# A change to a kernel

A Trainium2 kernel in Tile. Each change is traced through the code before it is run; then its result is given, and at the end why.

## The inputs

From the reference program:

~~~python
D_MODEL = 1024
BATCH = 1
SEQ = 1024
DEPTH = 2
N_MIXERS = 2
CONV_WIDTH = 31
HGRN_HEADS = 8
HGRN_KEY_DIM = D_MODEL // HGRN_HEADS
HGRN_VAL_DIM = D_MODEL // HGRN_HEADS
CHUNK = 64
N_GROUPS = 4
EXPERTS_PER_GROUP = 8
N_EXPERTS = N_GROUPS * EXPERTS_PER_GROUP
TOP_K_INNER = 2
D_EXPERT = 512
MOE_BLOCK = 128
NORM_EPS = 1e-6
kernel_name = 'hybrid_conformer_hgrn2_hmoe'
_drawn_inputs = setup_inputs
def setup_inputs(seed: int = 0) -> dict:
    key = jax.random.key(seed)
    keys = iter(jax.random.split(key, 32))
    n_conv = (DEPTH + 1) // 2
    n_hgrn = DEPTH // 2
    D = D_MODEL
    def nrm(shape, scale):
        return jax.random.normal(next(keys), shape, jnp.float32) * scale
    def gain(shape):
        return 1.0 + nrm(shape, 0.02)
    return {
        'x': nrm((BATCH, SEQ, D), 1.0),
        'conv_norm_w': gain((n_conv, D)),
        'conv_pw1_w': nrm((n_conv, D, 2 * D), D ** -0.5),
        'conv_pw1_b': nrm((n_conv, 2 * D), 0.02),
        'conv_dw_w': nrm((n_conv, CONV_WIDTH, D), CONV_WIDTH ** -0.5),
        'conv_dw_b': nrm((n_conv, D), 0.02),
        'conv_ln_g': gain((n_conv, D)),
        'conv_ln_b': nrm((n_conv, D), 0.02),
        'conv_pw2_w': nrm((n_conv, D, D), D ** -0.5),
        'conv_pw2_b': nrm((n_conv, D), 0.02),
        'hgrn_norm_w': gain((n_hgrn, D)),
        'hgrn_w_in': nrm((n_hgrn, D, 4 * D), D ** -0.5),
        'hgrn_gnorm_w': gain((n_hgrn, HGRN_VAL_DIM)),
        'hgrn_w_out': nrm((n_hgrn, D, D), D ** -0.5),
        'lower_bounds': nrm((DEPTH, D), 0.5),
        'ffn_norm_w': gain((DEPTH, D)),
        'router_grp_w': nrm((DEPTH, D, N_GROUPS), D ** -0.5),
        'router_grp_b': nrm((DEPTH, N_GROUPS), 0.01),
        'router_exp_w': nrm((DEPTH, D, N_GROUPS, EXPERTS_PER_GROUP), D ** -0.5),
        'router_exp_b': nrm((DEPTH, N_GROUPS, EXPERTS_PER_GROUP), 0.01),
        'moe_w_gate': nrm((DEPTH, N_EXPERTS, D, D_EXPERT), D ** -0.5),
        'moe_w_up': nrm((DEPTH, N_EXPERTS, D, D_EXPERT), D ** -0.5),
        'moe_w_down': nrm((DEPTH, N_EXPERTS, D_EXPERT, D), D_EXPERT ** -0.5),
        'final_norm_w': gain((D,)),
    }
def setup_inputs(seed=0):
    import zlib
    import numpy as np
    out = dict(_drawn_inputs(seed))
    spreads = {}
    factors = {'hgrn_gnorm_w': 3.299, 'router_grp_b': 5.076, 'router_exp_b': 3.058, 'final_norm_w': 2.904}
    for name, (base, spread) in spreads.items():
        noise = np.random.default_rng([zlib.crc32(name.encode()), seed]).standard_normal(out[name].shape)
        drawn = base * np.exp(spread * noise) if base else spread * noise
        out[name] = __import__('jax').numpy.asarray(drawn.astype(out[name].dtype))
    for name, factor in factors.items():
        out[name] = (out[name] * factor).astype(out[name].dtype)
    return out
~~~

## The kernel

This version passes the check below. Parts that the changes do not touch are left out, as marked.

~~~python
from contextlib import ExitStack
import concourse.bass as bass
import concourse.tile as tile
from concourse import mybir
from concourse._compat import with_exitstack
F32 = mybir.dt.float32
F32R = mybir.dt.float32r
BF = mybir.dt.bfloat16
I32 = mybir.dt.int32
U8 = mybir.dt.uint8
AF = mybir.ActivationFunctionType
OP = mybir.AluOpType
# ... lines 13 to 16 left out
T = 1024
D = 1024
P = 128
NT = T // P
KD = D // P
NE = 32
# ... lines 23 to 30 left out
NRING = 4
WB = 4
LEAD = 3
# ... lines 34 to 40 stand in the diff
LAST = (4, 0, 5, 1, 6, 2, 3, 7)
WOPL = (2, 3)
XRB = 3
# ... lines 44 to 50 left out
XNB = (2, 1)
YSB = (3, 2)
WIDE = 2 * (T + 32)
# ... lines 54 to 60 stand in the diff
NRING2 = (0, 3)
PAIRS = 7 * NE
NOV = 16
LISTED = (1, 0)
FMIN = 1e-8
CONV_PL = (0, 3)
# ... lines 67 to 73 left out
def trunk(ctx, tc, x, conv_norm_w, conv_pw1_w, conv_pw1_b, conv_dw_w, conv_dw_b, conv_ln_g, conv_ln_b,
# ... lines 75 to 82 left out
    ring = ctx.enter_context(tc.tile_pool(name="ring", bufs=NRING))
    const = ctx.enter_context(tc.tile_pool(name="const", bufs=1))
    dram = ctx.enter_context(tc.tile_pool(name="dram", bufs=1, space=DRAM))
    def pool_of(name, bufs, space=None):
        kw = {} if space is None else {"space": space}
        return tc.tile_pool(name=name, bufs=bufs, reuse_waits="tile", **kw)
    def apool(name, bufs, space=None, side=None):
        kw = {}
        if space is not None:
            kw["space"] = space
# ... lines 93 to 103 stand in the diff
    oD1 = dram.tile([T, R1 * P], F32, name="oD1")
    xD = [dram.tile([T, D], F32, name=f"xD{i}") for i in range(2)]
    yD = [dram.tile([2 * T, D], F32, name=f"yD{i}") for i in range(2)]
    ovD = [dram.tile([P, 2], I32, name=f"ovD{i}") for i in range(2)]
    ident = const.tile([P, P], F32, name="ident")
    upper = const.tile([P, P], BF, name="upper")
# ... lines 110 to 112 left out
    nc.vector.tensor_scalar(ident, jp, 0.0, None, op0=OP.is_equal)
    nc.vector.tensor_scalar(upper, jp, 0.0, None, op0=OP.is_gt)
    ones = const.tile([P, P], BF, name="ones")
    nc.vector.memset(ones, 1.0)
    iota_r = const.tile([P, P], F32, name="iota_r")
    nc.gpsimd.iota(iota_r, pattern=[[1, P]], base=0, channel_multiplier=0,
# ... lines 119 to 144 left out
    epst, one = ends[:, 0:1], ends[:, 1:2]
    nc.vector.memset(epst, EPS)
    nc.scalar.activation(one, epst, AF.Sqrt)
# ... lines 148 to 154 stand in the diff
        nc.sync.dma_start(rw[:, :, 4:36], router_exp_w[l].rearrange("(k p) g e -> p k (g e)", p=P))
        nc.sync.dma_start(rb[:, 0:4], bcast(router_grp_b[l], 4))
        nc.sync.dma_start(rb[:, 4:36], bcast(router_exp_b[l].rearrange("g e -> (g e)"), 32))
# ... lines 158 to 163 stand in the diff
             "cum": const.tile([P, NE], BF, name="ohc"),
             "small": const.tile([P, 16, NT], F32, name="small"),
             "rank": const.tile([P, 2, NT], F32, name="rank"),
             "rows": const.tile([P, NE], F32, name="rows"),
             "yidx": const.tile([P, NE], I32, name="yidx"), "tidx": const.tile([P, NE], I32, name="tidx"),
             "tiles": [], "groups": GROUPS[l], "l": l,
             "most": max(b - a for a, b in zip((0,) + GROUPS[l], GROUPS[l]))}
        return r
    def mixer_consts(t1, t2, t3, t4, lp):
# ... lines 173 to 190 left out
        for b, sh in ((8, 3), (16, 4), (32, 5)):
            nc.vector.tensor_scalar(m0, pI, sh, None, op0=OP.arith_shift_right)
            nc.vector.tensor_scalar(m1, tI, sh, None, op0=OP.arith_shift_right)
            if b == 8:
                nc.vector.tensor_tensor(m2, m0, m1, op=OP.is_equal)
                nc.vector.tensor_tensor(m3, tI, pI, op=OP.is_ge)
                nc.vector.tensor_tensor(msk[0], m2, m3, op=OP.mult)
            nc.vector.tensor_scalar(m2, m0, 1, None, op0=OP.bitwise_xor)
            nc.vector.tensor_tensor(m2, m2, m1, op=OP.is_equal)
            nc.vector.tensor_tensor(m3, m1, m0, op=OP.is_gt)
            nc.vector.tensor_tensor(msk[b], m2, m3, op=OP.mult)
    def split_half(pool, raw, i):
        hi = pool.tile([P, 1024], F32R, name="wh", bufs=WB)
        lo = pool.tile([P, 1024], F32R, name="wl", bufs=WB)
        r = raw[:, i * 1024:(i + 1) * 1024]
        nc.scalar.activation(hi, r, AF.Copy)
        nc.vector.tensor_tensor(lo, r, hi, op=OP.subtract)
        return hi, lo
    def split(pool, raw):
        for i in range(2):
            yield split_half(pool, raw, i)
    class InOrder:
        def __init__(self):
            self.last = {}
        def __enter__(self):
            self.at = nc.cur_bb
            self.n = len(self.at.bb.instructions)
        def __exit__(self, *_):
            assert nc.cur_bb is self.at
            for i in self.at.bb.instructions[self.n:]:
                if i.engine in (ET.PE, ET.DVE, ET.Activation):
                    if i.engine in self.last:
                        tc.add_manual_dep(i, self.last[i.engine], mybir.DependencyInfo(
                            mybir.DependencyClass.NoSync, mybir.DependencyReason.DATA), reason="in order")
                    self.last[i.engine] = i.name
    def split2(pool, raw, name, eng):
        hi = pool.tile([P, 2048], F32R, name=name + "h")
        lo = pool.tile([P, 2048], F32R, name=name + "l")
        nc.scalar.activation(hi, raw, AF.Copy)
        eng.tensor_tensor(lo, raw, hi, op=OP.subtract)
        return hi, lo
    def split_psum(hi, lo, ps):
        turned[1] = nc.scalar.activation(hi, ps, AF.Copy)
        turned[2] = nc.vector.tensor_tensor(lo, ps, hi, op=OP.subtract)
# ... lines 235 to 249 left out
    def norm(pool, src, wbc, dst=None, scale=False):
        if dst is None:
            dst = pool.tile([P, D], F32, name="xn")
        ss = pool.tile([P, 4], F32, name="ss")
        nc.scalar.activation(dst, src, AF.Square, accum_out=ss[:, 0:1])
# ... lines 255 to 262 left out
    turned = [None, None, None]
    def transpose_n(pp, src, c0, n=4, tag="tp", every=None):
        t = pp.tile([P, 512], F32, name=tag, **({"bufs": 2} if tag == "sc" else {}))
# ... lines 266 to 269 left out
    def rows_T(pp, src, hi, lo, cs, nb=KD, tag="tp", every=None):
# ... lines 271 to 274 left out
    def rows_mm(ps, sh, sl, w2, ks, i0=0, i1=None):
        last = len(ks) - 1
        for i, k in list(enumerate(ks))[i0:i1]:
            wh, wl = w2[k // 2]
# ... lines 279 to 299 left out
            nc.tensor.matmul(lg[:36, :P], router["rw"][:, k, :], xt[:, k * P:(k + 1) * P],
                             start=(k == 0), stop=(k == KD - 1))
# ... lines 302 to 304 left out
        i = len(router["tiles"])
        router["tiles"].append(j)
# ... lines 307 to 312 left out
    def route(pool, router, i0, i1, ps):
# ... lines 314 to 345 left out
        tb = ps[:, P:P + NE]
# ... lines 347 to 358 left out
                j = router["tiles"][i0 + i]
# ... lines 360 to 364 left out
        at = [(i, s) for i in range(n) for s in range(2)]
# ... lines 366 to 389 left out
    def mixer_out(pool, pp, l, router, items, w2, fw, ppo=None, more=None):
# ... lines 391 to 393 left out
        for i, (j, _, ks) in enumerate(items):
# ... lines 395 to 405 left out
            r = tail_a(pool, router, l, j, ps, res, fw)
            done = (j, res, r)
        tail_b(pool, pp, router, l, *done)
# ... lines 409 to 431 left out
            return w[bass.ds(e, 1), :, cs].rearrange("e p x -> (e p) x")
        return w[l, e].rearrange("(p k) f -> p (k f)", p=P)[:, cs]
# ... lines 434 to 440 stand in the diff
            else:
                ring2 = slots[-1]
            mp = held.enter_context(pool_of(f"moe{l}", 2))
            pp = held.enter_context(pool_of(f"moeps{l}", 2, PSUM))
            over = ring2
            scat = []
            slots = [p for s in slots for p in ([ring2] * NRING2[l] if s is None else [s])]
            blocks = moe_blocks(l)
            nb = NE + LISTED[l]
            lg, st, ohs, small, rank, yidx, tidx, listed = (
                router[k] for k in ("lg", "st", "ohs", "small", "rank", "yidx", "tidx", "listed"))
            gates = mp.tile([P, NE], F32, name="gates", bufs=1)
            gp = mp.tile([P, 2, NT, 3], BF, name="gp", bufs=1)
            xgs = [mp.tile([P, D], F32, name=f"xg{i}", bufs=1) for i in range(2)]
            for t in xgs:
                nc.gpsimd.memset(t, 0.0)
            order = {key: i for i, key in enumerate(moe_chunks(l))}
            early = dict(zip(order, raws))
            g4 = lg[:, :, 0:4]
            gm, m1, m2 = small[:, 0], small[:, 1], small[:, 2]
            def rows_of(tbv, n, yi, ti, pool):
# ... lines 462 to 464 left out
                nc.vector.tensor_scalar(f[:, 2], f[:, 1], 0.0, pcol[:, 2:3], op0=OP.is_equal, op1=OP.mult)
# ... lines 466 to 508 left out
            qv = mp.tile([P, 2, NT, 6], BF, name="qv", bufs=1)
# ... lines 510 to 514 left out
            def list_rest():
# ... lines 516 to 526 left out
                while sh < PAIRS:
                    dst = cum[:, i]
# ... lines 529 to 549 left out
                    for i, j in enumerate(router["tiles"]):
                        nc.gpsimd.tensor_copy(qv[:, :, i, 1], slotbase[:, :, j])
                nc.vector.tensor_copy(qv[:, :, :, 2:5], gp)
                for s in range(2):
                    t = rp.tile([P, NT, NE], F32, name="rk")
                    nc.vector.tensor_tensor(t, st[:, s], iota_r[:, None, :NE].to_broadcast([P, NT, NE]), op=OP.mult)
# ... lines 556 to 562 left out
            def scatter(y, idx):
# ... lines 564 to 566 left out
                for o in scat:
                    tc.declare_no_dep(s.ins, o.ins, reason="rows of other places")
                scat.append(s)
            def x_T(xg, xt=None, b=None):
                xh, xl = xt or (mp.tile([P, KD, P], F32R, name="xh"), mp.tile([P, KD, P], F32R, name="xl"))
                for b in (0, 1) if b is None else (b,):
# ... lines 573 to 575 left out
            def mm_half(ps, xt, w, kk):
                xh, xl = xt
                wh, wl = (t.rearrange("p (k f) -> p k f", k=2) for t in w)
                for k in range(2):
                    for x_, w_ in ((xh, wh), (xh, wl), (xl, wh)):
                        done = nc.tensor.matmul(ps, x_[:, kk + k], w_[:, k], start=(kk + k == 0 and x_ is xh and w_ is wh),
                                                stop=(kk + k == KD - 1 and x_ is xl))
                return done
            def mm_in(ps, xt, raw, c):
                for z, w in enumerate(split(mp, raw)):
                    done = mm_half(ps, xt, w, 4 * c + 2 * z)
                return done
            def h_T(pg, pu, name="hh"):
                h = mp.tile([P, FE], F32, name=name, bufs=HB)
                nc.scalar.activation(h, pg, AF.Silu)
                nc.vector.tensor_tensor(h, pu, h, op=OP.mult)
                return h
            def h_T2(h):
                hh = mp.tile([P, KF, P], F32R, name="hth", bufs=HB)
                hl = mp.tile([P, KF, P], F32R, name="htl", bufs=HB)
# ... lines 596 to 598 left out
            def mm_down_half(pd, ht, w, kk):
                hh, hl = ht
                wh, wl = w
                for n in range(2):
                    ns = slice(n * 512, (n + 1) * 512)
                    nc.tensor.matmul(pd[:, ns], hh[:, kk], wh[:, ns], start=(kk == 0), stop=False)
                    nc.tensor.matmul(pd[:, ns], hh[:, kk], wl[:, ns], start=False, stop=False)
                    turned[0] = nc.tensor.matmul(pd[:, ns], hl[:, kk], wh[:, ns], start=False, stop=(kk == KF - 1))
            def mm_down(pd, ht, raw, c):
                for z, w in enumerate(split(mp, raw)):
                    mm_down_half(pd, ht, w, 2 * c + z)
            def finish(pd, gate, idx):
                y = mp.tile([P, D], F32, name="y", bufs=YSB[l])
                nc.scalar.activation(y, pd, AF.Copy, scale=gate)
                scatter(y, idx)
            def entry(i, tag):
                ob = mp.tile([P, 2], I32, name="ob" + tag, bufs=1)
                src = bass.AP(tensor=ovD[l].tensor, offset=ovD[l].offset, ap=[[2, P], [1, 2]])
                nc.sync.dma_start(ob, src[bass.ds(i, 1), :].to_broadcast([P, 2]))
                ev = nc.values_load(ob[0:1, 1:2], engines=[ET.SP], min_val=0, max_val=NE - 1)
                obf = mp.tile([P, 1], F32, name="obf", bufs=1)
                nc.vector.tensor_copy(obf, ob[:, 0:1])
                rel = mp.tile([P, 2, NT], F32, name="rel", bufs=1)
# ... lines 622 to 631 stand in the diff
                og = mp.tile([P, 1], F32, name="og" + tag, bufs=1)
                rows_of(tb, 1, oy, ot, rp)
                sum3(og, tb[:, 2:5], 1, rp)
                return ev, ot, oy, og
            first = {}
            def get(key):
                if key in early:
                    return early.pop(key)
                pool = slots[order[key] % len(slots)]
                e = first["e"][0] if key[0] == NE else key[0]
                return load_w(moe_src(l, e, *key[1:]), pool)
            def cols(e):
                if e < NE:
                    return tidx[:, e:e + 1], yidx[:, e:e + 1], gates[:, e:e + 1]
                return first["e"][1][:, 0:1], first["e"][2][:, 0:1], first["e"][3][:, 0:1]
            xt, hs, pgs, pus, pds = {}, {}, {}, {}, {}
            inorder = InOrder()
            seq = moe_halves(l)
            raw_of, ready = {}, {}
            def prepare(n):
                if n >= len(seq):
                    return
                i, part, c, z = seq[n]
                key = (blocks[i], part, c)
                if z == 0:
                    raw_of[key] = get(key)
                with inorder:
# ... lines 659 to 664 stand in the diff
            nvt = mp.tile([P, 1], I32, name="nvt", bufs=1)
            nc.vector.tensor_tensor(past, cnt[:, None, :].to_broadcast([P, 7, NE]),
                                    slotbase[:, 0, 1:8, None].to_broadcast([P, 7, NE]), op=OP.is_gt)
# ... lines 668 to 670 left out
            with tc.If(nv > nb - NE):
                rp = apool(f"routex{l}", 1)
                gate_table(None)
                rp.release()
                rp = apool(f"restx{l}", 1)
                list_rest()
                with tc.For_i(nb - NE, nv, 1) as it:
                    ev, ot, oy, og = entry(it, "b")
                    oxg = mp.tile([P, D], F32, name="y", bufs=YSB[l])
                    nc.gpsimd.memset(oxg, 0.0)
                    gather(oxg, ot[:, 0:1])
# ... lines 682 to 684 left out
                    for c in range(2):
                        mm_in(opg, oxt, load_w(moe_src(l, ev, 'g', c), over), c)
                    for c in range(2):
                        mm_in(opu, oxt, load_w(moe_src(l, ev, 'u', c), over), c)
                    oht = h_T2(h_T(opg, opu))
                    opd = pp.tile([P, D], F32, name="pd", bufs=3 - PGB)
                    for c in range(2):
                        mm_down(opd, oht, load_w(moe_src(l, ev, 'd', c), over), c)
                    finish(opd, og, oy[:, 0:1])
# ... lines 694 to 701 stand in the diff
            if KEEPL[l]:
                y = mp.tile([P, D], F32, name="y", bufs=YSB[l])
                nc.gpsimd.memset(y, 0.0)
                scatter(y, cols(NE - 1)[1])
            def turn_h(i):
                with inorder:
                    hs[i] = h_T2(hs[i])
            def gate_h(i):
                with inorder:
                    nc.vector.tensor_tensor(hs[i], pus.pop(i), hs[i], op=OP.mult)
            for n, (i, part, c, z) in enumerate(seq):
                if KEEPL[l] and i == nb - 1 and part == 'd':
                    break
                prepare(n + LEAD)
                e = blocks[i]
                s_ = ('g', 'u', 'd').index(part) * 4 + 2 * c + z
                with inorder:
                    if part == 'g':
                        if s_ == 0:
                            pgs[i] = pp.tile([P, FE], F32, name="pg", bufs=PGB)
                        done = mm_half(pgs[i], xt[i], ready.pop(n), 4 * c + 2 * z)
                    elif part == 'u':
                        if s_ == 4:
                            pus[i] = pp.tile([P, FE], F32, name="pu", bufs=PGB)
                        mm_half(pus[i], xt[i], ready.pop(n), 4 * c + 2 * z)
                    else:
                        if s_ == 8:
                            pds[i] = pp.tile([P, D], F32, name="pd", bufs=3 - PGB)
                        mm_down_half(pds[i], hs[i], ready.pop(n), 2 * c + z)
# ... lines 731 to 738 left out
                if i == 1 and s_ == 3:
                    gate_table(done.ins)
                    rp.release()
                    rp = apool(f"rest{l}", 1)
                if s_ == (1 if KEEPL[l] and i == nb - 1 else 2) and i:
                    turn_h(i - 1)
                if s_ == 4:
                    hs[i] = mp.tile([P, FE], F32, name="hh", bufs=HB)
                    with inorder:
                        nc.scalar.activation(hs[i], pgs.pop(i), AF.Silu)
                if s_ in (5, 6) and i + 1 < nb:
                    with inorder:
# ... lines 751 to 755 left out
                if KEEPL[l] and s_ == 11 and i == nb - 2:
                    with inorder:
# ... lines 758 to 760 left out
                if s_ == 11 or (i == 0 and s_ == 7):
# ... lines 762 to 764 left out
                    if i == 4 and l == 0:
                        mixer_consts(rp.tile([P, 2, 7, NE], F32, name="act").rearrange("p a b e -> p (a b e)"),
                                     rp.tile([P, 2, PAIRS], F32, name="cum").rearrange("p a b -> p (a b)"),
# ... lines 768 to 773 stand in the diff
                e = blocks[-1]
                gate_h(nb - 1)
                turn_h(nb - 1)
                for m in range(n + LEAD, len(seq)):
                    prepare(m)
                ends = range(n, len(seq))
            else:
                for i in (nb - 2, nb - 1):
                    if i in pds:
                        with inorder:
                            finish(pds.pop(i), cols(blocks[i])[2], cols(blocks[i])[1])
            left = after(mp)
            if KEEPL[l]:
                pd = pp.tile([P, D], F32, name="pd", bufs=3 - PGB)
                with inorder:
                    for m in ends:
                        _, _, c, z = seq[m]
                        mm_down_half(pd, hs[nb - 1], ready.pop(m), 2 * c + z)
                yh, yl = ((kept or mp).tile([P, KD, P], F32R, name=nm).rearrange("p k f -> p (k f)") for nm in ("xh", "xl"))
                moved = nc.scalar.activation(yh, pd, AF.Copy, scale=cols(e)[2])
                nc.vector.scalar_tensor_tensor(yl, pd, cols(e)[2], yh, op0=OP.mult, op1=OP.subtract)
                t = mp.tile([P, 1], F32, name="obf", bufs=1)
                with tc.issue_after(moved.ins):
                    nc.scalar.activation(t, epst, AF.Sqrt)
                if last:
                    with tc.issue_after(turned[0].ins):
                        last(mp, pp, left, yh, yl, ring2)
            rp.release()
            return left + (yh, yl)
    def places_of(pool, l, tidx):
        place = pool.tile([P, NT, P], F32R, name="place" if l == 0 else "xh")
        rel = pool.tile([P, NT], F32, name="rel", bufs=1)
        nc.vector.tensor_tensor(rel, tidx[:, NE - 1:NE].to_broadcast([P, NT]), slotbase[:, 0], op=OP.subtract)
        nc.vector.tensor_tensor(place, iota_r[:, None, :].to_broadcast([P, NT, P]),
                                rel[:, :, None].to_broadcast([P, NT, P]), op=OP.is_equal)
        return place
    def with_last(ps, j, h, place, yh, yl):
        for n in range(2):
            ns = slice(n * 512, (n + 1) * 512)
            o = ps[n] if isinstance(ps, list) else ps[:, ns]
            if h is not None:
                nc.tensor.matmul(o, ident, h[:, ns], start=True, stop=False)
            nc.tensor.matmul(o, place[:, j], yh[:, ns], start=(h is None), stop=False)
# ... lines 817 to 819 left out
    x8 = x2.rearrange("(m r) d -> r m d", r=NT)
    Q = P + 4
    HD = D // 2
# ... lines 823 to 830 stand in the diff
        ct = [t.rearrange("p (j d) -> p j d", j=NT // 2) for t in scr]
        vecs = co_pool.tile([P, 40], F32, name="vecs")
        dwT = co_pool.tile([P, KD, CW], F32, name="dwT")
        dwb = co_pool.tile([P, HD], F32, name="dwb")
        low = [ring4.tile([P, WIDE], F32, name="wraw") for i in range(2)]
        res = {c: low[0][:, i * T:(i + 1) * T] for i, c in enumerate(CONV_PL)}
        us = {c: low[1][:, i * (32 + T):(i + 1) * (32 + T)] for i, c in enumerate(CONV_DVE)}
        axp = tc.alloc_tile_pool(name="a1x", bufs=1, side="right")
        with tc.tile_pool(name="a1", bufs=2) as ap, tc.tile_pool(name="a1ps", bufs=2, space=PSUM) as pp:
            xh = axp.tile([P, KD, T], F32R, name="xh")
            xl = axp.tile([P, KD, T], F32R, name="xl")
            slots = [t[:, :D] for t in us.values()] + [res[c] for c in CONV_PL] + [scr[i // 2][:, i % 2 * D:(i % 2 + 1) * D] for i in range(4)]
            nw, zfs, dr, xns, xrs = slots[0], slots[1], slots[-1][:CW], slots[2:4], slots[4:]
            vr = ap.tile([40, P], F32, name="vr", bufs=1)
            nc.scalar.dma_start(nw, bcast(conv_norm_w[0], D))
            for i in range(2):
                t = ring.tile([P, 2048], F32, name="wraw")
                xrs += [t[:, :D], t[:, D:]]
            raws = {}
            def in_weights(c, z):
                raws[z] = load_w(pw1[:, :, z * D + c // 2 * 256:z * D + c // 2 * 256 + 256])
# ... lines 852 to 912 left out
            last, built = {}, {}
# ... lines 914 to 926 left out
            def conv_tensor(c, rh, rl):
                i = CONV_PE.index(c)
                for g in range(4):
                    wc = []
                    for z, nm in ((zh, "wch"), (zl, "wcl")):
                        w = ap.tile([P, NK, 32], F32R, name="wc", bufs=3)
                        on_pl = z is zh and (c in HI_PL or g in HI_G)
                        built[c, g] = (nc.gpsimd if on_pl else nc.vector).tensor_tensor(
                            w, m32[:, None, :].to_broadcast([P, NK, 32]), z[:, i, g, :, None].to_broadcast([P, NK, 32]),
                            op=OP.mult)
                        wc.append(w)
# ... lines 938 to 940 left out
                    for n, (r_, w_, d) in enumerate([(r_, wc[0], d) for d in range(10) for r_ in (rh, rl)] +
# ... lines 942 to 947 left out
                    if g % 2:
                        o0 = c * P + (g - 1) * 32 - HD
                        for b in range(2):
                            nc.vector.tensor_tensor(
                                ct[b][:, :, o0:o0 + 64].rearrange("p j (g c) -> p g j c", g=2), pc[:, :, 4 * b:4 * b + 4],
                                dwb[:, o0:o0 + 64].rearrange("p (g c) -> p g c", g=2)[:, :, None, :]
                                .to_broadcast([P, 2, NT // 2, 32]), op=OP.add)
# ... lines 955 to 961 left out
                        nc.tensor.transpose(t[:, a], by_token(c, 4 * b + a), ident)
                    nc.scalar.activation(ct[b][:, :, c * P - HD:c * P - HD + P], t, AF.Copy)
# ... lines 964 to 970 stand in the diff
                if c in CONV_PE:
                    u = ap.tile([P, 4, 2, Q], F32, name="u8", bufs=1)
# ... lines 973 to 980 left out
                for z in (1, 0):
                    rv = raws[z].rearrange("p (k c) -> p k c", k=KD)[:, :, (c % 2) * P:(c % 2) * P + P]
                    wh = ap.tile([P, KD, P], F32R, name="wh")
                    wl = ap.tile([P, KD, P], F32R, name="wl")
                    nc.scalar.activation(wh, rv, AF.Copy)
                    (nc.gpsimd if n == 0 else nc.vector).tensor_tensor(wl, rv, wh, op=OP.subtract)
                    w2[z] = wh, wl
                for z, hf in ((1, 0), (0, 0), (1, 1), (0, 1)) if n == 0 else ((1, 0), (1, 1), (0, 0), (0, 1)):
                        wh, wl = w2[z]
                        pa = pp.tile([P, 512], F32, name="pa", bufs=3)
                        for k in range(KD):
                            for w_, x_ in ((wh, xh), (wh, xl), (wl, xh)):
                                nc.tensor.matmul(pa, w_[:, k], x_[:, k, hf * 512:(hf + 1) * 512],
                                                 start=(k == 0 and w_ is wh and x_ is xh),
                                                 stop=(k == KD - 1 and w_ is wl))
                        pa, uh = pa.rearrange("p (r m) -> p r m", r=4), uv[hf]
                        if z:
                            nc.scalar.activation(uh, pa, AF.Sigmoid, bias=vecs[:, 8 + c:9 + c])
# ... lines 999 to 1013 left out
            wp = tc.alloc_tile_pool(name="a2w", bufs=1, side="right", reuse_waits="tile")
# ... lines 1015 to 1019 left out
        with tc.tile_pool(name="a2", bufs=2, reuse_waits="tile") as ap, \
                pool_of("a2po", 2, PSUM) as ppo, pool_of("a2ps", 4 - LGB - RTB[0], PSUM) as pp:
            w2 = []
            for q in range(4):
                raw = load_w(pw2[:, 2 * q:2 * q + 2, :])
                hi = wp.tile([P, 2048], F32R, name=f"w2{q}h")
                lo = wp.tile([P, 2048], F32R, name=f"w2{q}l")
                eng, dep = W2LO[q]
# ... lines 1028 to 1036 left out
            raws = first_chunks(0, SLOT0[:NRING])
            def prep(j):
# ... lines 1039 to 1059 left out
                for b in range(2):
                    t = transpose_n(pp, n, 4 * b)
                    for a in range(4):
                        c = 4 * b + a
                        nc.scalar.activation(s[:, c], t[:, a * P:(a + 1) * P], AF.Silu,
# ... lines 1065 to 1069 left out
                xr = ap.tile([P, D], F32, name="xr", bufs=XRB)
# ... lines 1071 to 1073 left out
            mixer_out(ap, pp, 0, router, [(j, prep, range(KD)) for j in range(NT)], w2, fw, ppo,
                      lambda: raws.extend(first_chunks(0, SLOT0[NRING:], NRING)))
        wp.release()
    w_in = hgrn_w_in[0].rearrange("(k p) c -> p k c", p=P)
    w_out = hgrn_w_out[0].rearrange("(k p) c -> p k c", p=P)
    def in_chunk(hp, z):
        return load_w(w_in[:, :, z * D + hp * 256:z * D + hp * 256 + 256])
    def fetch(pool):
        held = []
        for i in range(NT // 2):
            t = pool.tile([P, 2048], F32, name="wraw")
            for q in range(2):
# ... lines 1086 to 1106 stand in the diff
    xl = xp.tile([P, KD, T], F32R, name="xl")
    bw = apool("b1w", 1)
    with pool_of("b2ps", 1, PSUM) as pp:
        with tc.tile_pool(name="b0", bufs=2, side="right", reuse_waits="tile") as b0:
# ... lines 1111 to 1124 stand in the diff
                    ns = slice(n * 512, (n + 1) * 512)
                    nc.vector.tensor_tensor(h[:, ns], ps[n], y0[:, ns], op=OP.add)
# ... lines 1127 to 1138 stand in the diff
            def head_out(hd):
                p_ = hq[hd % 2]
                return p_.tile([P, T], F32, name="q"), p_.tile([P, T], F32, name="f"), p_.tile([P, NT, 2, P], F32, name="vg")
            first_out = head_out(0)
            def w_T(raw, hi):
                rv = raw.rearrange("p (k c) -> p k c", k=KD)[:, :, hi * P:(hi + 1) * P]
                wh = bw.tile([P, KD, P], F32R, name="wqh", bufs=2)
                wl = bw.tile([P, KD, P], F32R, name="wql", bufs=2)
                nc.scalar.activation(wh, rv, AF.Copy)
                nc.vector.tensor_tensor(wl, rv, wh, op=OP.subtract)
                return wh, wl
            def proj_T(dst, w, hf, func):
                wh, wl = w
                hs_ = slice(hf * 512, (hf + 1) * 512)
                pa = pp.tile([P, 512], F32, name="pa", bufs=2)
                for k in range(KD):
                    for w_, x_ in ((wh, xh), (wh, xl), (wl, xh)):
                        nc.tensor.matmul(pa, w_[:, k], x_[:, k, hs_],
                                         start=(k == 0 and w_ is wh and x_ is xh),
                                         stop=(k == KD - 1 and w_ is wl))
                nc.scalar.activation(dst[:, hs_], pa, func)
            def w_rows(ri, rg, hi):
                wh = bi.tile([P, KD, 2, P], F32R, name="wih")
                wl = bi.tile([P, KD, 2, P], F32R, name="wil")
                for z, raw in enumerate((ri, rg)):
                    rv = raw.rearrange("p (k c) -> p k c", k=KD)[:, :, hi * P:(hi + 1) * P]
                    nc.scalar.activation(wh[:, :, z], rv, AF.Copy)
                    nc.vector.tensor_tensor(wl[:, :, z], rv, wh[:, :, z], op=OP.subtract)
                return wh, wl
            def proj_rows(dst, w, js_):
                wh, wl = w
                for j in js_:
                    js = slice(j * P, (j + 1) * P)
                    pa = pp.tile([P, 512], F32, name="pa", bufs=2)
                    for k in range(KD):
                        for x_, w_ in ((xh, wh), (xh, wl), (xl, wh)):
                            nc.tensor.matmul(pa[:, :256], x_[:, k, js], w_[:, k].rearrange("p z c -> p (z c)"),
                                             start=(k == 0 and w_ is wh and x_ is xh),
# ... lines 1177 to 1196 stand in the diff
                kk = hp_.tile([P, T], F32, name="kk")
                pr = hp_.tile([P, T], F32, name="pr")
                sx = hp_.tile([P, T], F32, name="sx")
                nc.vector.tensor_scalar(f, f, lbv[:, 1, hd:hd + 1], lbv[:, 0, hd:hd + 1], op0=OP.mult, op1=OP.add)
                nc.vector.tensor_scalar(pr, f, FMIN, None, op0=OP.max)
                nc.scalar.activation(kk, f, AF.Identity, bias=one, scale=-1.0)
                nc.gpsimd.tensor_tensor(g, g, gnw[:, None, :].to_broadcast([P, NT, P]), op=OP.mult)
# ... lines 1204 to 1211 left out
                nc.vector.tensor_tensor(s4[:, :, 0, :], s4[:, :, 0, :],
                                        p4[:, :, 1, 1:2].to_broadcast([P, NB, 2]), op=OP.mult)
                nc.vector.tensor_tensor(p4[:, :, 1, :], p4[:, :, 1, :],
                                        p4[:, :, 0, 1:2].to_broadcast([P, NB, 2]), op=OP.mult)
# ... lines 1216 to 1233 left out
                CH, HT = NT // 2, T // 2
# ... lines 1235 to 1272 left out
                while b < P:
                    n = HT // (2 * b)
                    tall = tt[:, cur, :T // b].rearrange("p (n h) -> p n h", h=2)
                    for hf in range(2):
                        hs_ = slice(hf * HT, (hf + 1) * HT)
# ... lines 1278 to 1319 left out
                for c4 in range(2):
# ... lines 1321 to 1327 left out
                    pos.append(po)
                nc.vector.tensor_scalar(vv, vv, 1.0 / P, EPS, op0=OP.mult, op1=OP.add)
                rs = rsqrt_small(hp_, vv, NT)
                for c in range(NT):
                    nc.scalar.activation(o[:, c], pos[c // 4][:, c % 4], AF.Copy, scale=rs[:, c:c + 1])
                nc.vector.tensor_tensor(o, o, g, op=OP.mult)
# ... lines 1334 to 1347 stand in the diff
            hq[0].release()
            keep = apool("keep1a", NR1 // 2)
            wp = apool("c2w", 1)
            w2 = []
            for q in range(4):
                raw = load_w(w_out[:, 2 * q:2 * q + 2, :])
                hi, lo = split2(wp, raw, f"w2{q}", nc.gpsimd if q in WOPL else nc.vector)
                w2.append((hi.rearrange("p (k d) -> p k d", k=2), lo.rearrange("p (k d) -> p k d", k=2)))
            cp = apool("c1", 1)
            oq = apool("c1o", 1)
            os_ = [o6]
            held, orows, pair = [], [], [None]
            def rows_of_heads(j, pool, pp):
                r = slice(j * P, (j + 1) * P)
                orow = cp.tile([P, R1 * P], F32, name="orow")
                orows.append(nc.sync.dma_start(orow, oD1[r, :]))
                if j % 2 == 0:
                    pair[0] = pool.tile([P, 2048], F32, name="wraw")
                res = pair[0][:, j % 2 * D:(j % 2 + 1) * D]
                held.append(res)
                with tc.issue_after(orows[-1].ins):
# ... lines 1369 to 1397 left out
    slots = [ring] * NRING + [ring2] * R21 + [None]
    with pool_of("c2", 2) as ap, pool_of("c2ps", 4 - LGB - RTB[1], PSUM) as pp:
        fw = wide(ap, ffn_norm_w[1], "fw")
        with tc.issue_after(orows[FC].ins):
            raws = first_chunks(1, slots[:NRING + R21])
# ... lines 1403 to 1420 left out
    def ahead(mp):
# ... lines 1422 to 1424 left out
        ys = [(ring, ring2)[FSLOT[j]].tile([P, 2048], F32, name="wraw") for j in range(YFIRST)]
# ... lines 1426 to 1428 left out
    def final(mp, pp, left, yh, yl, ring2x):
        ys, place, fw = left
        for j in range(len(ys), NT):
            ys.append(ring2x.tile([P, 2048], F32, name="wraw"))
# ... lines 1433 to 1436 left out
        for j in range(NT):
            y0, y1 = ys[j][:, :D], ys[j][:, D:]
# ... lines 1439 to 1456 left out
def kernel(**inputs):
# ... lines 1458 to 1464 left out
    for name in _INS:
        a = _np.ascontiguousarray(inputs[name])
        arrays[f"in_{name}_dram"] = a
        args.append(nc.dram_tensor(f"in_{name}_dram", a.shape, _mybir.dt.from_np(a.dtype), kind="ExternalInput").ap())
    for i, (shape, dtype) in enumerate(_OUTS):
        dt = _mybir.dt.from_np(_np.dtype(dtype))
        args.append(nc.dram_tensor(f"out_{i}_dram", shape, dt, kind="ExternalOutput").ap())
# ... lines 1472 to 1476 left out
~~~

## The check

Each version is built for the chip and then run in the instruction-level simulator with its race detector on. The run must end, and the outputs must be finite and agree with the reference within bounds. A version can fail by a data race, a semaphore race, a deadlock, NaN or inf, wrong values, a read of memory that it has not written, or a refusal by the build. The simulator fills memory that was never written with NaN and refuses most reads of bytes that still belong to an earlier tile. Tile gives a tile its slot at its first write; tiles of one tag take their slots in the order in which the code first writes them, while other ready work may be reordered; a deadlock over slots is found when the kernel is built. The race detector takes semaphore waits and drains, with what follows from them, as order. Queue order serves between TensorE's matmuls and transposes, except in the row-tile case below; on another engine it does not order a compute instruction's write after an earlier compute instruction's read, whatever the distance. It also counts as data races, when nothing orders them, two engines on one PSUM bank and 32-partition quadrant, reads included; two matmuls from different row tiles of one tiling mode into one bank and quadrant; and two Pool instructions in which different Q7 cores both read or both write the same 16 partitions, the cores being counted from each operand's start partition. A wait on an engine's compute instruction covers its earlier compute instructions. Most reads of SBUF or PSUM bytes last written under another tensor's name are refused, padding included.

## Change 1, to the kernel above

~~~diff
--- before.py
+++ after.py
@@ -34,7 +34,6 @@
 HB = 1
 PGB = 1
 OB = (1, 1)
-YB = 4
 FC = 2
 NPRE = 2
 NR1 = 4
@@ -54,7 +53,6 @@
 RTB = (False, True)
 RPRI = (0, 300)
 WAT = (4, 6)
-YDVE = (0,)
 KEEPL = (True, True)
 FSLOT = (0, 0, 1, 1, 1, 0, 0, 2)
 YFIRST = 7
@@ -93,11 +91,11 @@
         if side is not None:
             kw["side"] = side
         return tc.alloc_tile_pool(name=name, bufs=bufs, reuse_waits="tile", **kw)
-    wides = [None]
+    wides, loads = [None], [None]
     def load_w(ap3, pool=None):
         t = (pool or ring).tile([P, WIDE if pool is wides[0] else 2048], F32, name="wraw")[:, :2048]
         v = t if len(ap3.shape) == 2 else t.rearrange("p (a b) -> p a b", a=ap3.shape[1])
-        nc.sync.dma_start(v, ap3)
+        loads[0] = nc.sync.dma_start(v, ap3)
         return t
     hD = dram.tile([T, D], F32, name="hD")
     rD = dram.tile([T, D], F32, name="rD")
@@ -148,7 +146,7 @@
     lbv = const.tile([P, 2, KD], F32, name="lbv")
     nc.vector.memset(one, 1.0)
     msk = {b: const.tile([P, P], U8, name=f"m{b}") for b in (0, 8, 16, 32)}
-    def load_router(l):
+    def router_weights(l):
         rw = const.tile([P, KD, 36], F32, name="rw")
         rb = const.tile([P, 36], F32, name="rb")
         nc.sync.dma_start(rw[:, :, 0:4], router_grp_w[l].rearrange("(k p) g -> p k g", p=P))
@@ -158,6 +156,8 @@
         fcol = const.tile([P, KD], F32, name="fcol")
         nc.sync.dma_start(fcol, ffn_norm_w[l].rearrange("(k p) -> p k", p=P))
         nc.vector.tensor_tensor(rw, rw, fcol[:, :, None].to_broadcast([P, KD, 36]), op=OP.mult)
+        return rw, rb
+    def load_router(l, rw, rb):
         r = {"rw": rw, "rb": rb, "lg": const.tile([P, NT, 36], F32, name="lgall"),
              "st": const.tile([P, 2, NT, NE], BF, name="est"),
              "ohs": const.tile([P, NT, NE], BF, name="ohs"),
@@ -434,7 +434,7 @@
     def first_chunks(l, pools, i0=0):
         keys = moe_chunks(l)[i0:]
         return [load_w(moe_src(l, *keys[i]), pool) for i, pool in enumerate(pools)]
-    def moe(l, router, raws, slots, after, last=None, kept=None):
+    def moe(l, router, raws, slots, after, last=None, kept=None, mid=None):
         with ExitStack() as held:
             if NRING2[l]:
                 ring2 = held.enter_context(pool_of(f"ring2{l}x", NRING2[l]))
@@ -622,10 +622,11 @@
                 nc.vector.tensor_scalar(rel, place, obf, None, op0=OP.subtract)
                 tb = pp.tile([P, 8], F32, name="tp")
                 for s in range(2):
+                    pl1 = mp.tile([P, NT, P], BF, name="pl1", bufs=1)
+                    nc.vector.tensor_tensor(pl1, iota_r[:, None, :].to_broadcast([P, NT, P]),
+                                            rel[:, s, :, None].to_broadcast([P, NT, P]), op=OP.is_equal)
                     for j in range(NT):
-                        pl1 = mp.tile([P, P], BF, name="pl1")
-                        nc.vector.tensor_scalar(pl1, iota_r, rel[:, s, j:j + 1], None, op0=OP.is_equal)
-                        nc.tensor.matmul(tb[:, 0:6], pl1, qv[:, s, j], start=(s == 0 and j == 0),
+                        nc.tensor.matmul(tb[:, 0:6], pl1[:, j], qv[:, s, j], start=(s == 0 and j == 0),
                                          stop=(s == 1 and j == NT - 1))
                 oy = mp.tile([P, 1], I32, name="oy" + tag, bufs=1)
                 ot = mp.tile([P, 1], I32, name="ot" + tag, bufs=1)
@@ -659,6 +660,8 @@
                     ready[n] = split_half(mp, raw_of[key], z)
             gather(xgs[0], cols(0)[0])
             gather(xgs[1], cols(1)[0])
+            for n in range(LEAD - 1):
+                prepare(n)
             cnt = counts()
             past = mp.tile([P, 7, NE], F32, name="past", bufs=1)
             nvf = mp.tile([P, 1], F32, name="nvf", bufs=1)
@@ -694,8 +697,7 @@
                 rp.release()
             scat.clear()
             rp = apool(f"route{l}", 1)
-            for n in range(LEAD - 1):
-                prepare(n)
+            inorder = InOrder()
             with inorder:
                 xt[0] = x_T(xgs[0])
             prepare(LEAD - 1)
@@ -768,6 +770,8 @@
                                      rp.tile([P, 7, NE], F32, name="code").rearrange("p b e -> p (b e)"),
                                      rp.tile([P, PAIRS], F32, name="sel2"),
                                      pp.tile([P, 16], F32, name="tp"))
+                    if i == 16 and mid:
+                        mid()
                     if i == 20 and nb > NE:
                         first["e"] = entry(0, "a")
             if KEEPL[l]:
@@ -823,8 +827,8 @@
     npe = len(CONV_PE)
     uD = [dram.tile([P, 4, 2 * Q], F32, name=f"uD{i}") for i in range(npe)]
     zD = dram.tile([P, npe, CW], F32, name="zD")
-    ring3 = apool("ring30", 2)
-    ring4 = apool("ring40", 2)
+    ring3 = apool("ring30", 2, side="right")
+    ring4 = apool("ring40", 2, side="right")
     wides[0] = ring4
     with tc.tile_pool(name="convo", bufs=1) as co_pool:
         scr = [ring3.tile([P, 2048], F32, name="wraw") for i in range(2)]
@@ -964,7 +968,7 @@
             moved = {}
             for n, c in enumerate(ORDER):
                 if n == 3:
-                    router = load_router(0)
+                    router = load_router(0, *router_weights(0))
                 if n % 2 == 0 and n:
                     for z in (1, 0):
                         in_weights(c, z)
@@ -1086,21 +1090,25 @@
                 j = 2 * i + q
                 held.append(t[:, q * D:(q + 1) * D])
                 nc.sync.dma_start(held[j], hD[j * P:(j + 1) * P, :])
-        ys = [ring.tile([P, 2048], F32, name="wraw") for _ in range(2)]
+        ys = [read0(ring4, j) for j in range(2)]
         raws = [in_chunk(0, z) for z in range(2)]
-        for j, y in enumerate(ys):
-            read0(y, j)
-        return held, raws, ys
-    def read0(y, j):
-        return nc.sync.dma_start(y.rearrange("p (s d) -> p s d", s=2),
+        ys += [read0(ring3, j) for j in range(2, 4)]
+        return held, raws + [in_chunk(0, z) for z in range(2, 4)], ys
+    def read0(pool, j):
+        y = pool.tile([P, WIDE if pool is ring4 else 2048], F32, name="wraw")[:, :2048]
+        loads[0] = nc.sync.dma_start(y.rearrange("p (s d) -> p s d", s=2),
                                  yD[0].rearrange("(s t) d -> t s d", s=2)[j * P:(j + 1) * P])
+        return y
     keep = apool("keep0", NRING, side="right")
     kept = apool("kept", 1, side="right")
+    later = []
+    def next_router():
+        with tc.issue_after(loads[0].ins):
+            later.extend(router_weights(1))
     held, raws, ys, place, yh, yl = moe(0, router, raws, SLOT0 + [keep] * NRING,
-                                        lambda mp: fetch(keep) + (places_of(kept, 0, router["tidx"]),), kept=kept)
-    ring4.release()
-    ring3.release()
-    router = load_router(1)
+                                        lambda mp: fetch(keep) + (places_of(kept, 0, router["tidx"]),), kept=kept,
+                                        mid=next_router)
+    router = load_router(1, *later)
     ob = apool("b2o", 1)
     xp = apool("bx", 1)
     xh = xp.tile([P, KD, T], F32R, name="xh")
@@ -1111,14 +1119,9 @@
             nw = wide(b0, hgrn_norm_w[0], "nw")
             rows = []
             for j in range(NT):
-                if j >= len(ys):
-                    ys.append(b0.tile([P, 2 * D], F32, name="my", bufs=YB))
-                    loaded = read0(ys[j], j)
                 y0, y1 = ys[j][:, :D], ys[j][:, D:]
-                if j == 1:
-                    raws += [in_chunk(0, z) for z in range(2, 4)]
                 h = held[j]
-                (nc.vector if j in YDVE else nc.gpsimd).tensor_tensor(y0, y0, y1, op=OP.add)
+                nc.gpsimd.tensor_tensor(y0, y0, y1, op=OP.add)
                 ps = [pp.tile([P, 512], F32, name=nm, bufs=2 if nm == "po" else 1) for nm in (("po", "po"), ("st", "tp"))[j % 2]]
                 with_last(ps, j, h, place, yh, yl)
                 for n in range(2):
@@ -1127,12 +1130,18 @@
                 xn = norm(b0, h, nw, y1)
                 rows_T(pp, xn, xh, xl, slice(j * P, (j + 1) * P), tag="sc")
                 rows.append(h)
-            with tc.issue_after(loaded.ins):
+                if j == 2:
+                    third = turned[2]
+                if j + 4 < NT:
+                    ys.append(read0(ring3 if j > 1 else ring4, j + 4))
+            with tc.issue_after(loads[0].ins):
                 for j, h in enumerate(rows):
                     nc.sync.dma_start(rD[j * P:(j + 1) * P, :], h)
-        bi = apool("b1i", 1)
         kept.release()
         keep.release()
+        ring4.release()
+        ring3.release()
+        bi = apool("b1i", 1)
         hp_ = apool("b2", 1, side="right")
         hq = [apool(f"b2q{1 - i}", 1, side="right") for i in range(2)][::-1]
         if True:
@@ -1177,20 +1186,15 @@
                                              stop=(k == KD - 1 and x_ is xl))
                     nc.scalar.activation(dst[:, j, 0], pa[:, :P], AF.Copy)
                     nc.scalar.activation(dst[:, j, 1], pa[:, P:2 * P], AF.Silu)
-            def weights(hd):
-                return w_T(raws[0], hd % 2), w_T(raws[1], hd % 2), w_rows(raws[2], raws[3], hd % 2)
-            def projections(w, dst, halves):
+            def weights(hd, dep=None):
+                with tc.issue_after(dep.ins) if dep else ExitStack():
+                    w = w_T(raws[0], hd % 2), w_T(raws[1], hd % 2)
+                return w + (w_rows(raws[2], raws[3], hd % 2),)
+            def projections(w, dst, parts=((0, 0), (0, 1), (1, 0), (1, 1))):
                 q, f, vg = dst
-                for hs_ in halves:
-                    js_ = [j for hf in hs_ for j in range(4 * hf, 4 * hf + 4)]
-                    if hs_ == (1,):
-                        proj_rows(vg, w[2], js_)
-                    for hf in hs_:
-                        proj_T(q, w[0], hf, AF.Silu)
-                    for hf in hs_:
-                        proj_T(f, w[1], hf, AF.Sigmoid)
-                    if hs_ != (1,):
-                        proj_rows(vg, w[2], js_)
+                for z, hf in parts:
+                    proj_T((q, f)[z], w[z], hf, (AF.Silu, AF.Sigmoid)[z])
+                proj_rows(vg, w[2], range(NT))
                 return q, f, vg
             def recurrence(hd, q, f, vg, op_=ob):
                 v, g = vg[:, :, 0], vg[:, :, 1]
@@ -1334,14 +1338,14 @@
                 if hd < R1:
                     nc.sync.dma_start(oD1.rearrange("(j p) d -> p j d", p=P)[:, :, hd * P:(hd + 1) * P], o)
                 return o
-            ready = projections(weights(0), first_out, [(0,), (1,)])
+            ready = projections(weights(0, third), first_out, ((0, 0), (1, 0), (0, 1), (1, 1)))
             for hd in range(HEADS - 1):
                 now = ready
                 if hd % 2:
                     raws = [in_chunk((hd + 1) // 2, z) for z in range(4)]
                 w = weights(hd + 1)
                 o6 = recurrence(hd, *now)
-                ready = projections(w, head_out(hd + 1), [(0, 1)])
+                ready = projections(w, head_out(hd + 1))
             bi.release()
             bw.release()
             xp.release()
~~~

### Trace

1. Hunks in order.
- `YB`, `YDVE` are removed.
- `load_w` records its DMA in `loads[0]`.
- `load_router` is split; `router_weights(l)` writes const tags `rw`, `rb`, `fcol`.
- `moe` gains `mid`.
- `entry`: `pl1` becomes [P, NT, P] bf16, bufs=1, with one `tensor_tensor` per s.
- `prepare(0..1)` moves ahead of `tc.If`, touching tags `wh`, `wl` (WB=4). A fresh `InOrder` follows the If.
- `mid()` is called at i == 16.
- `ring3` and `ring4` move to the right side and are released later.
- `fetch`/`read0`: y tiles come from ring4 and ring3 (tag `wraw`), and all four `in_chunk` loads come from `ring`.
- b0 loop: tag `my` is gone, the adds all run on gpsimd, refills come at the end of a trip, `third` is set.
- `bi` is allocated after four releases.
- `weights` uses `issue_after`; `projections` is reordered.

2. Slots of `wh`/`wl` across the If. `split_half` allocates both from `mp` with bufs=WB=4. LEAD - 1 = 2, so `ready[0]` and `ready[1]` hold two slots of each tag from before the If until `ready.pop(0)` and `ready.pop(1)` in the main loop. Inside the If, `mm_in` and `mm_down` call `split(mp, raw)` on the same tags. Can the loop body starve? `split` is a generator: half z=0 is written and read by `mm_half`, then half z=1. At most two tiles are live per call, and each is released after its matmuls, whose other operands (`oxt`, `opg`) do not depend on the held tiles. Held 2 plus 2 free makes 4, so the body makes progress. After the If, `prepare(2)` takes a third slot and `prepare(0 + LEAD)` a fourth, before `ready.pop(0)` frees one. The count fits at exactly 4.

3. Raw sources of the moved `prepare`. For n=0,1 the key is the first chunk, with z=0 and then z=1. `get` pops it from `early`, which is defined above, so no new load is issued. `prepare`, `ready` and `inorder` are all defined before the moved lines. The If body loads into `over = ring2`. For l=0, NRING2[0]=0, so `ring2 = slots[-1]` is `keep`, which the moved lines do not touch.

4. `InOrder` edges. The first object's `last` names ACT and DVE instructions in the block before the If. A manual edge from after the If to those names would reach back across the If. The line `inorder = InOrder()` closes this: it rebinds a local of `moe`, the closures `prepare`, `turn_h` and `gate_h` read the new object, and its `last` is empty.

5. `pl1`. It is 8×128×2 = 2048 B against the old 2×256 B, a growth of 1.5 KiB in `mp`. The operands are fp32 SBUF broadcasts of `iota_r` and `rel`, both starting at partition 0, with a bf16 SBUF output on VectorE, which is legal. `pl1[:, j][p, m] = (m == rel[p, s, j])` equals the old value. With bufs=1, the s=1 tile waits for the eight s=0 matmuls. Those need only the s=0 tile, `qv` and `tb`, so no cycle forms. `start` remains on (0,0) only and `stop` on (1,7), one group in one bank.

6. `router_weights(1)` at i == 16 of layer 0. `const` has bufs=1, so the new `rw`, `rb` and `fcol` take the slots of layer 0's tiles. Who still reads those? The printed reader of `rw` is the logit matmul, reached through `mixer_out`, before `moe(0)`. `moe` unpacks `lg, st, ohs, small, rank, yidx, tidx, listed` and neither `rw` nor `rb`. The old `fcol` was read only by its multiply. The hook sits in a branch that also holds `i == 20` and `i == 4`, at the same depth. With nb = 33, i == 16 is reached. That the branch runs once per i follows from `s_ == 11`; lines 762 to 764 are left out. `later` then holds two items, matching `load_router(l, rw, rb)`. The `issue_after(loads[0].ins)` edge points back to an SP weight load, already traced in the same block. `moe(1)` passes no `mid`.

7. Right-side pool order. The allocation order is ring3, ring4, axp, wp, keep, kept, b0. The release order at the end is b0, `kept`, `keep`, `ring4`, `ring3`, which is the exact reverse. `wp.release()` comes before `keep`; the release of axp is left out. On the left, `co_pool` and the moe pools open and close as before. `bi` is allocated above `bw` and released first.

8. Space in the b0 phase. Newly live are ring3 at 2×8192 = 16384 B and ring4 at 2×WIDE×4 = 2×2112×4 = 16896 B, together 33280 B. Gone from b0 is `my` at 4×8192 = 32768 B. `bi` (`wih` and `wil`, 8192 B each, 16384 B) was allocated after b0 had closed, ahead of the releases, and now comes after them. The net change in this phase is 33280 − 32768 = 512 B, a small growth. In the conv and moe(0) phases the same pools are live on the other side, so the totals are unchanged there except for the 1.5 KiB from step 5. The full moe total cannot be formed from the printed lines.

9. y slots, run by hand. `fetch` gives ys[0], ys[1] from ring4 and ys[2], ys[3] from ring3, two slots each.
- Trip 0 appends ys[4] from ring4, after the last use of ys[0] (the `norm` writes into `y1`, `rows_T` reads it).
- Trip 1 gives ys[5] from ring4.
- Trip 2 gives ys[6] from ring3, replacing ys[2]; trip 3 gives ys[7], replacing ys[3].
- Trips 4 to 7 append nothing, since `j + 4 < NT` fails.
The list index equals j each time, and every refill waits only on a trip already traced. In `fetch`, the ring3 and ring4 slots last held expert weights through SLOT0, whose value is left out. `fetch` is called after `for m in range(n + LEAD, len(seq)): prepare(m)`, so every raw chunk has its split traced earlier. `read0` uses WIDE for ring4, the same as `load_w`, and only `[:, :2048]` is written and read.

10. `ring` slots. Before the change `fetch` took two y tiles and two chunks from `ring`. Now it takes four chunks, which fills NRING=4. They are read by `weights(0)` and `weights(1)` and replaced at hd=1. Nothing in the printed b0 loop allocates from `ring`; the body of `wide` is left out.

11. yD[0] ordering. Rows for j=2,3 are now read inside `fetch`, beside j=0,1. All scatters of layer 0 are traced before `after(mp)`, including the zero `scatter(y, cols(NE - 1)[1])`. `declare_no_dep` links only scatter to scatter, so the read keeps its tracked dependence. The source is the same tracked tensor `yD[0]`.

12. The gpsimd add for j=0. Its operands are in SBUF on partitions 0 to 127, the same cores own the same partitions, and no PSUM operand is involved. It is legal.

13. `third` and `weights`. `turned[2]` is the DVE subtract in `split_psum` of trip 2's `rows_T`. The NoSync edge puts the `wql` subtracts behind it. Trip 2 does not read `wqh` or `wql`, so no cycle forms. `w_rows` stays outside the `with` and waits for `bi`, which follows the releases; those depend on the b0 loop and the rD stores only.

14. `projections`. Parts (0,0), (1,0), (0,1), (1,1) cover both halves of `q` (Silu) and `f` (Sigmoid), and `proj_rows(vg, w[2], range(NT))` covers j=0..7. Tag `pa` with bufs=2 rotates with each tile read by ScalarE straight after its group. The hf=1 parts read `xh` columns written by trips 4 to 7, which need `po`, `st`, `tp` and `sc`, not `pa`.

15. Weighing. No printed line shows a fault. The riskiest new access is holding `ready[0..1]` in tags `wh`/`wl` across the `tc.If` loop that rotates the same tags; `bufs=WB` with WB=4 leaves two slots free and closes it. Next in risk are the SBUF growth from `pl1` and the right-side placement, whose totals are not printed. The version is expected to pass.

Verdict before the run: it passes the check (chance of passing: 70 in 100).

### Result

The version deadlocked.

~~~text
DeadlockException: Deadlock detected!
Tile wraw_4550 (needed by I-4551, InstDMACopy from kernel.py::98) is waiting for a slot of tag 'wraw' (without tag= or offset=, a tile's tag is its name) of pool 'ring40' (bufs=2); all of that tag's slots are held by wraw_3220, wraw_3222.
Tile wraw_4497 (needed by I-4498, InstDMACopy from kernel.py::98) is waiting for a slot of tag 'wraw' (without tag= or offset=, a tile's tag is its name) of pool 'ring30' (bufs=2); all of that tag's slots are held by wraw_3216, wraw_3218.
Tile wraw_4410 (needed by I-4411, InstDMACopy from kernel.py::98) is waiting for a slot of tag 'wraw' (without tag= or offset=, a tile's tag is its name) of pool 'ring' (bufs=4); all of that tag's slots are held by wraw_2193, wraw_2195, wraw_2197, wraw_4379.
Tile wh_3795 (needed by I-3580, BassTileConditionalBlock from kernel.py::674) is waiting for a slot of tag 'wh' (without tag= or offset=, a tile's tag is its name) of pool 'moe0' (bufs=4); only 2 of that tag's slots are held (by wh_3543, wh_3547), but this control-flow block can't start until as many are free as its body uses.
If the tiles on a line above must be live at the same time, raise bufs= for their tag or give some of them another tag.
  line 1476, in kernel: with _tile.TileContext(nc, schedule_with_timeline_sim=True) as tc:
~~~

## Trying a fix

The last tile line names the fault: `wh_3795`, wanted by the conditional block I-3580, uses tag `wh` of pool `moe0`, bufs=4. Two slots are held, by `wh_3543` and `wh_3547`, and the block cannot start until as many are free as its body uses; two are too few. The change set this off by tracing `for n in range(LEAD - 1): prepare(n)` before `tc.If(nv > nb - NE)`: LEAD - 1 = 2 halves, popped by `ready.pop(n)` only after the block. The two therefore wait on each other. The `wraw` waits in `ring40`, `ring30` and `ring` likely follow, as undrained chunks. One repair is to hold no `wh` or `wl` tile across the block. Tracing the halves after it needs no SBUF; raising WB or adding tags would cost 4096 B per slot and tag.

~~~diff
--- before.py
+++ after.py
@@ -661,6 +661,4 @@
             gather(xgs[0], cols(0)[0])
             gather(xgs[1], cols(1)[0])
-            for n in range(LEAD - 1):
-                prepare(n)
             cnt = counts()
             past = mp.tile([P, 7, NE], F32, name="past", bufs=1)
@@ -699,4 +697,6 @@
             rp = apool(f"route{l}", 1)
             inorder = InOrder()
+            for n in range(LEAD - 1):
+                prepare(n)
             with inorder:
                 xt[0] = x_T(xgs[0])
~~~

No `wh` or `wl` tile is live when the conditional block starts, so all four slots of each tag are free for it. Afterwards the first halves, `prepare(LEAD - 1)` and `prepare(n + LEAD)` need four, as in the passing kernel, and `InOrder` stays in one block. No space is added, and the same moe code serves both layers. The remaining risk is a second fault hidden by this deadlock, in the moved rings, the `mid` hook or the refills; passing is likelier. Chance of passing: 82 in 100.

The patched version passed the check.

The run confirms that moving the two halves back behind the block cures the deadlock; the patched version was not run on a chip. The three `wraw` waits are gone too, so they followed from it. The patch gives up one part of the change, the early `prepare(0)` and `prepare(1)`, and keeps the rest. The other place to mend is `split` inside the block, with tags of its own; that costs SBUF, whose total is not printed.

## Why change 1 failed

The rule that decides the case comes from the build's message: where the body does not use the tiles held across it, as here, a control-flow block starts only when as many slots of a tag are free as its body uses. The message prints no count, but two free slots were too few, although at most two tiles of a tag need be live in the body at once. The patched version passes with four free, although the body makes 12 tiles of each tag: the need is at most `bufs`. Before the change both early `prepare` calls stood behind the block, so it started with all of the tag's slots free.

On a chip. The build stops while the instructions are being ordered, so no program exists and nothing reaches a chip.

The trace in hindsight. Step 2 reached the right tags and closed them wrongly: "Held 2 plus 2 free makes 4, so the body makes progress." It assumed that a control-flow block takes slots one at a time as its body runs, as straight-line code does, and set the peak of two live tiles against the free slots.

The printed code held the signs: two tiles per tag written before `tc.If` and still read after it, six calls of `split` in the body that make 12 tiles of each tag, and the removed lines that had kept `prepare(n)` behind the If. Step 15 named this as the riskiest access and repeated the error with "leaves two slots free and closes it". Step 3 checked only the sources of the moved lines. The patched version passed with the rest of the change in place.

To carry over. When a tile is first written ahead of a control-flow block such as `tc.If` and still has readers behind it, check whether the block's body allocates the same tag of the same pool. Where the body does not use the held tiles, as here, the block starts only when as many slots are free as its body uses, so compare that need (at most `bufs`), not the peak live count, with bufs minus the slots held across it.
